# A change to a kernel

A Trainium2 kernel in Tile. Each change is traced through the code before it is run; then its result is given, and at the end why.

## The inputs

From the reference program:

~~~python
D_MODEL = 1024
BATCH = 1
SEQ = 1024
DEPTH = 2
HEAD_DIM = 64
ROT_DIM = HEAD_DIM // 4
ROPE_THETA = 500000.0
Q_BLOCK = 128
EPS = 1e-6
FOX_HEADS = D_MODEL // (2 * HEAD_DIM)
FOX_WIDTH = FOX_HEADS * HEAD_DIM
FOX_FGATE_BIAS = 3.0
DIFF_V_DIM = 2 * HEAD_DIM
DIFF_HEADS = D_MODEL // (2 * DIFF_V_DIM)
DIFF_WIDTH = DIFF_HEADS * DIFF_V_DIM
DSA_HEADS = D_MODEL // (2 * HEAD_DIM)
DSA_NOPE = HEAD_DIM - ROT_DIM
DSA_WIDTH = DSA_HEADS * HEAD_DIM
DSA_KV_RANK = 128
IDX_HEADS = 4
IDX_DIM = 64
IDX_TOPK_MAX = 256
SB_HEADS = D_MODEL // (2 * HEAD_DIM)
SB_WIDTH = SB_HEADS * HEAD_DIM
D_FF = 2816
CONV_WIDTH = 3
EVEN_SPLITS = (FOX_WIDTH, FOX_WIDTH, FOX_WIDTH, FOX_HEADS,
               DIFF_WIDTH, DIFF_WIDTH, DIFF_WIDTH)
ODD_SPLITS = (DSA_WIDTH, DSA_KV_RANK, ROT_DIM, IDX_HEADS * IDX_DIM, IDX_HEADS, IDX_DIM,
              SB_WIDTH, SB_WIDTH, SB_WIDTH)
EVEN_IN = sum(EVEN_SPLITS)
ODD_IN = sum(ODD_SPLITS)
N_EVEN = (DEPTH + 1) // 2
N_ODD = DEPTH // 2
def setup_inputs(seed: int = 0) -> dict:
    key = jax.random.key(seed)
    ks = jax.random.split(key, 24)
    f32 = jnp.float32
    def nrm(k, shape, scale):
        return jax.random.normal(k, shape, f32) * scale
    return {
        "x": nrm(ks[0], (BATCH, SEQ, D_MODEL), 1.0),
        "positions": jnp.broadcast_to(jnp.arange(SEQ, dtype=jnp.int32), (BATCH, SEQ)),
        "attn_norm": 1.0 + nrm(ks[1], (DEPTH, D_MODEL), 0.02),
        "ffn_norm": 1.0 + nrm(ks[2], (DEPTH, D_MODEL), 0.02),
        "final_norm": 1.0 + nrm(ks[3], (D_MODEL,), 0.02),
        "ev_w_in": nrm(ks[4], (N_EVEN, D_MODEL, EVEN_IN), D_MODEL ** -0.5),
        "ev_fgate_b": FOX_FGATE_BIAS + nrm(ks[5], (N_EVEN, FOX_HEADS), 0.1),
        "ev_lambda_q1": nrm(ks[6], (N_EVEN, HEAD_DIM), 0.1),
        "ev_lambda_k1": nrm(ks[7], (N_EVEN, HEAD_DIM), 0.1),
        "ev_lambda_q2": nrm(ks[8], (N_EVEN, HEAD_DIM), 0.1),
        "ev_lambda_k2": nrm(ks[9], (N_EVEN, HEAD_DIM), 0.1),
        "ev_subln": 1.0 + nrm(ks[10], (N_EVEN, DIFF_V_DIM), 0.02),
        "ev_w_out": nrm(ks[11], (N_EVEN, D_MODEL, D_MODEL), D_MODEL ** -0.5),
        "od_w_in": nrm(ks[12], (N_ODD, D_MODEL, ODD_IN), D_MODEL ** -0.5),
        "od_kv_norm": 1.0 + nrm(ks[13], (N_ODD, DSA_KV_RANK), 0.02),
        "od_w_uk": nrm(ks[14], (N_ODD, DSA_KV_RANK, DSA_HEADS, DSA_NOPE), DSA_KV_RANK ** -0.5),
        "od_w_uv": nrm(ks[15], (N_ODD, DSA_KV_RANK, DSA_HEADS, HEAD_DIM), DSA_KV_RANK ** -0.5),
        "od_w_out": nrm(ks[16], (N_ODD, D_MODEL, D_MODEL), D_MODEL ** -0.5),
        "ffn_w_in": nrm(ks[17], (DEPTH, D_MODEL, 2 * D_FF), D_MODEL ** -0.5),
        "ffn_conv_w": nrm(ks[18], (DEPTH, CONV_WIDTH, 2 * D_FF), CONV_WIDTH ** -0.5),
        "ffn_conv_b": nrm(ks[19], (DEPTH, 2 * D_FF), 0.02),
        "ffn_w_out": nrm(ks[20], (DEPTH, D_FF, D_MODEL), D_FF ** -0.5),
    }
def setup_inputs(seed=0):
    import zlib
    import numpy as np
    out = dict(_drawn_inputs(seed))
    spreads = {}
    factors = {'ffn_norm': 2.899,
     'final_norm': 8.975,
     'ev_fgate_b': 35.48,
     'ev_lambda_q1': 3.25,
     'ev_lambda_k2': 8.0,
     'ev_subln': 3.816,
     'od_kv_norm': 8.0,
     'ffn_conv_b': 2.997}
    for name, (base, spread) in spreads.items():
        noise = np.random.default_rng([zlib.crc32(name.encode()), seed]).standard_normal(out[name].shape)
        drawn = base * np.exp(spread * noise) if base else spread * noise
        out[name] = __import__('jax').numpy.asarray(drawn.astype(out[name].dtype))
    for name, factor in factors.items():
        out[name] = (out[name] * factor).astype(out[name].dtype)
    return out
~~~

## The kernel

This version passes the check below. Parts that the changes do not touch are left out, as marked.

~~~python
import math
from contextlib import ExitStack
import numpy as np
import concourse.bass as bass
import concourse.tile as tile
from concourse import mybir
F32 = mybir.dt.float32
# ... lines 8 to 13 stand in the diff
PSUM = bass.MemoryType.PSUM
DRAM = bass.MemoryType.DRAM
P = 128
D = 1024
S = 1024
NT = S // P
KT = D // P
HD = 64
ROT = 16
FF = 2816
NF = FF // P
# ... lines 25 to 31 stand in the diff
    def __init__(self, ctx, tc, A, out, dbg):
        self.tc, self.nc, self.A, self.out, self.dbg = tc, tc.nc, A, out, dbg
        self.ctx = ctx
        ep = ctx.enter_context
        self.cst = ep(tc.tile_pool(name="cst", bufs=1))
        self.ps = ep(tc.tile_pool(name="ps", bufs=1, space=PSUM))
        self.dr = ep(tc.tile_pool(name="dr", bufs=1, space=DRAM))
        self.hp = ep(tc.tile_pool(name="hp", bufs=1))
# ... lines 40 to 46 stand in the diff
        self.nc.tensor.matmul(out, lhsT, rhs, start=start, stop=stop, skip_group_check=True)
    def dump(self, name, ap_dst, src):
        if self.dbg is not None and name in self.dbg:
            self.nc.sync.dma_start(ap_dst(self.dbg[name]), src)
    def consts(self):
        nc, cst, A = self.nc, self.cst, self.A
        self.identf = cst.tile([P, P], F32, name="identf")
# ... lines 54 to 56 left out
        self.identb = cst.tile([P, P], BF16, name="identb")
        nc.vector.tensor_copy(self.identb, self.identf)
        self.zeros = cst.tile([P, P], F32, name="zeros")
        nc.gpsimd.memset(self.zeros, 0.0)
        self.ones = cst.tile([P, P], F32, name="ones")
        nc.gpsimd.memset(self.ones, 1.0)
# ... lines 63 to 66 left out
        for m, base in ((self.cmaskf, 0), (self.smask, -1)):
            nc.gpsimd.memset(m, 0.0)
            nc.gpsimd.affine_select(out=m, in_=m, compare_op=ALU.is_ge, fill=NEG, base=base,
                                    pattern=[[-1, P]], channel_multiplier=1)
        nc.vector.tensor_copy(self.cmask, self.cmaskf)
        self.g_attn = cst.tile([P, 2, KT], F32, name="g_attn")
        nc.sync.dma_start(self.g_attn, A["attn_norm"])
        self.g_ffn = cst.tile([P, 2, KT], F32, name="g_ffn")
        nc.sync.dma_start(self.g_ffn, A["ffn_norm"])
        self.convw = cst.tile([P, 2, 2 * NF, 4], F32, name="convw")
        nc.sync.dma_start(self.convw[:, :, :, 0:3], A["conv_w"])
        nc.sync.dma_start(self.convw[:, :, :, 3], A["conv_b"])
        self.kvn = cst.tile([P, 1], F32, name="kvn")
        nc.sync.dma_start(self.kvn, A["kv_norm"])
        self.subln = cst.tile([P, 1], F32, name="subln")
        nc.sync.dma_start(self.subln, A["subln"])
        self.fb = cst.tile([P, 8], F32, name="fb")
        nc.sync.dma_start(self.fb, A["fgate_b"].to_broadcast([P, 8]))
        with self.tc.tile_pool(name="ct", bufs=1) as ct:
            self.rope_tables(ct)
            self.lam(ct)
    def rope_tables(self, ct):
        nc, cst = self.nc, self.cst
        pos = ct.tile([P, NT], I32, name="pos")
        nc.sync.dma_start(pos, self.A["positions"])
# ... lines 92 to 101 left out
        c3 = float(np.float32(2 * math.pi - c1 - c2))
        magic = 12582912.0
        lim = 3.1415925
        for dst, turn, shift in ((self.sin, 0.0, 0.0), (self.cos, 0.25, math.pi / 2)):
            nc.vector.tensor_scalar(kk, ang, 1.0 / (2 * math.pi), turn, op0=ALU.mult, op1=ALU.add)
            nc.vector.tensor_scalar(kk, kk, magic, None, op0=ALU.add)
            nc.vector.tensor_scalar(kk, kk, magic, None, op0=ALU.subtract)
            nc.vector.scalar_tensor_tensor(dst, kk, -c1, ang, op0=ALU.mult, op1=ALU.add)
            nc.vector.scalar_tensor_tensor(dst, kk, -c2, dst, op0=ALU.mult, op1=ALU.add)
            nc.vector.scalar_tensor_tensor(dst, kk, -c3, dst, op0=ALU.mult, op1=ALU.add)
            if shift:
                nc.vector.tensor_scalar(dst, dst, shift, None, op0=ALU.add)
            nc.vector.tensor_scalar(dst, dst, -lim, lim, op0=ALU.max, op1=ALU.min)
            nc.scalar.activation(dst, dst, AF.Sin)
    def lam(self, ct):
        nc, cst = self.nc, self.cst
        lamq = ct.tile([P, 4, HD], F32, name="lamq")
        for i, n in enumerate(("lq1", "lk1", "lq2", "lk2")):
            nc.sync.dma_start(lamq[:, i], self.A[n].to_broadcast([P, HD]))
        pr = ct.tile([P, 2, HD], F32, name="lampr")
        sm = ct.tile([P, 2], F32, name="lamsm")
        for i in range(2):
            nc.vector.tensor_tensor(pr[:, i], lamq[:, 2 * i], lamq[:, 2 * i + 1], op=ALU.mult)
            nc.vector.tensor_reduce(sm[:, i:i + 1], pr[:, i], axis=AX.X, op=ALU.add)
        nc.scalar.activation(sm, sm, AF.Exp)
        self.neglam = cst.tile([P, 1], F32, name="neglam")
        nc.vector.tensor_tensor(self.neglam, sm[:, 1:2], sm[:, 0:1], op=ALU.subtract)
        nc.vector.tensor_scalar(self.neglam, self.neglam, -LAM_INIT, None, op0=ALU.add)
    def H(self, name):
        return self.hp.tile([P, KT, 512], F32R, name=name, tag="H", bufs=4)
    def lo(self, eng, dst, src, hi):
        getattr(self.nc, eng).tensor_tensor(dst, src, hi.bitcast(F32), op=ALU.subtract)
    def wunit(self, pool, src, shape, key, bufs, hi_eng="scalar", lo_eng="gpsimd"):
        nc = self.nc
        n = 1
        for s in shape:
            n *= s
        raw = pool.tile([P] + list(shape), F32, name=f"r{key}", tag=f"r{key}", bufs=bufs[0])
        nc.sync.dma_start(raw, src)
        hi = pool.tile([P] + list(shape), F32R, name=f"h{key}", tag=f"h{key}", bufs=bufs[1])
        lo = pool.tile([P] + list(shape), F32R, name=f"l{key}", tag=f"l{key}", bufs=bufs[2])
# ... lines 143 to 148 left out
    def mean_square(self, src, n, pool):
# ... lines 150 to 152 left out
        nc.scalar.activation(sq[:, :n], src, AF.Square, accum_out=ss)
        rs = pool.tile([P, 1], F32, name="rs", tag="rs", bufs=8)
        nc.vector.tensor_scalar(rs, ss, 1.0 / n, EPS, op0=ALU.mult, op1=ALU.add)
        nc.gpsimd.tensor_tensor(rs, rs, self.mhalf[:, 0:1], op=ALU.pow)
        return rs
    def norm_half(self, xt, g, pool, names):
        nc = self.nc
        xn = []
        for x in xt:
            rs = self.mean_square(x, D, pool)
            y = pool.tile([P, D], F32, name="xn", tag="y", bufs=5)
            nc.vector.tensor_scalar(y, x, rs, None, op0=ALU.mult)
            xn.append(y)
        hh, hl = self.H("hh" + names), self.H("hl" + names)
        for d in range(KT):
            t = self.psB()
            for j in range(4):
                nc.tensor.transpose(t[:, j * P:(j + 1) * P], xn[j][:, d * P:(d + 1) * P], self.identf)
            nc.scalar.activation(hh[:, d], t, AF.Copy, scale=g[:, d:d + 1])
            nc.vector.scalar_tensor_tensor(hl[:, d], t, g[:, d:d + 1], hh[:, d].bitcast(F32),
                                           op0=ALU.mult, op1=ALU.subtract)
        return hh, hl
    def three(self, out, sh, sl, mh, ml, start, stop):
        self.mm(out, sh, mh, start, False)
        self.mm(out, sh, ml, False, False)
        self.mm(out, sl, mh, False, stop)
# ... lines 179 to 183 left out
    def proj_tok(self, units, h, t, n):
# ... lines 185 to 188 left out
        for hi, lo in units:
            for j in range(hi.shape[1]):
# ... lines 191 to 193 left out
    def new_qk(self, pool, parity):
        return pool.tile([P, S], F32R, name="qs", tag="qs", bufs=4)
    def evac_q(self, ps, QA, QB, half):
        nc = self.nc
        c = slice(half * 512, half * 512 + 512)
        nc.scalar.activation(QA[0:64, c], ps[0:64], AF.Copy, scale=0.125)
        nc.scalar.activation(QB[64:128, c], ps[64:128], AF.Copy, scale=0.125)
        nc.vector.scalar_tensor_tensor(QA[64:128, c], ps[0:64], 0.125, QA[0:64, c].bitcast(F32),
                                       op0=ALU.mult, op1=ALU.subtract)
        nc.vector.scalar_tensor_tensor(QB[0:64, c], ps[64:128], 0.125, QB[64:128, c].bitcast(F32),
                                       op0=ALU.mult, op1=ALU.subtract)
    def evac_k(self, ps, KA, KB, KL, half):
        nc = self.nc
        c = slice(half * 512, half * 512 + 512)
        nc.scalar.activation(KA[0:64, c], ps[0:64], AF.Copy)
        nc.scalar.activation(KB[64:128, c], ps[64:128], AF.Copy)
        self.lo("vector", KL[0:64, c], ps[0:64], KA[0:64, c])
        self.lo("vector", KL[64:128, c], ps[64:128], KB[64:128, c])
    def dup_k(self, KA, KB):
        self.nc.sync.dma_start(KA[64:128].bitcast(F32), KA[0:64].bitcast(F32))
        self.nc.sync.dma_start(KB[0:64].bitcast(F32), KB[64:128].bitcast(F32))
# ... lines 215 to 234 stand in the diff
        nc = self.nc
        for half in range(2):
            o = self.psB()
            b0 = 4 * half
            nk = b0 + 4
            jobs = [[(j, 0)] for j in range(nk - 2)] + [[(nk - 2, 0), (nk - 1, 256)]]
            for job in jobs:
# ... lines 242 to 244 left out
                for j, off in job:
                    q0 = max(j, b0)
                    c = off
                    if j == nk - 1:
                        nc.tensor.transpose(t[:, c:c + P], self.zeros, self.identf)
# ... lines 250 to 254 left out
                    spans.append((j, off, c))
# ... lines 256 to 260 left out
                for j, a, z in spans:
                    ps = lhs(j)
                    for m, (st, which) in enumerate(ps):
                        self.mm(o[:, 512 - (z - a):512], st, (hi if which == "hi" else lo)[:, a:z],
                                j == 0 and m == 0, j == nk - 1 and m == len(ps) - 1)
            evac(half, o)
    def evac_head(self, pool, feat):
        nc = self.nc
        def f(half, o):
            t = pool.tile([P, 512], F32, name="oa", tag="oa", bufs=1)[0:HD]
            nc.scalar.activation(t, o[64:128], AF.Copy)
            t2 = pool.tile([P, 512], F32, name="ob", tag="ob", bufs=1)[0:HD]
            nc.vector.tensor_tensor(t2, o[0:64], t, op=ALU.add)
            nc.sync.dma_start(self.OT[half][feat:feat + HD], t2)
        return f
# ... lines 276 to 289 stand in the diff
    def rope(self, v, M, t, pool):
        nc = self.nc
        c = self.cos[:, t, None, :].to_broadcast([P, M, 8])
        s = self.sin[:, t, None, :].to_broadcast([P, M, 8])
        tm = pool.tile([P, 4, M, 8], F32, name="rp", tag=f"rp{M}", bufs=2)
        x1, x2 = v[:, :, 0:8], v[:, :, 8:16]
        nc.gpsimd.tensor_tensor(tm[:, 0], x1, c, op=ALU.mult)
# ... lines 297 to 299 left out
        nc.gpsimd.tensor_tensor(x1, tm[:, 0], tm[:, 1], op=ALU.subtract)
        nc.gpsimd.tensor_tensor(x2, tm[:, 2], tm[:, 3], op=ALU.add)
    def v_split(self, ps, V, t, heads):
        nc = self.nc
        for a in range(heads // 2):
            src = ps[:, a * P:(a + 1) * P].rearrange("p (h d) -> p h d", h=2)
# ... lines 306 to 309 left out
    def even_attn(self, h):
        nc, tc, A = self.nc, self.tc, self.A
        with ExitStack() as st:
            ep = st.enter_context
            wp = ep(tc.tile_pool(name="wp", bufs=1))
            qk = ep(tc.tile_pool(name="qk", bufs=1))
            vp = ep(tc.tile_pool(name="vp", bufs=1))
            pp = ep(tc.tile_pool(name="pp", bufs=1))
            pt = ep(tc.tile_pool(name="pt", bufs=1))
            WB = (2, 2, 2)
            def unit(src, shape):
                return self.wunit(wp, src, shape, "a", WB)
            V = []
            y = pp.tile([P, NT, 8], F32, name="fy")
            for g in range(2):
                n = 264 if g == 0 else 256
                us = [unit(A["w0v"][g, u, :, :, :n], [4, n]) for u in range(2)]
                vv = [self.new_v(vp) for _ in range(2)]
                for t in range(NT):
                    o = self.proj_tok(us, h, t, n)
                    self.v_split(o, vv, t, 4)
                    if g == 0:
                        nc.vector.tensor_tensor(y[:, t], o[:, 256:264], self.fb, op=ALU.add)
                V += vv
            e = pp.tile([P, NT, 8], F32, name="fe")
            a = pp.tile([P, NT, 8], F32, name="fa")
            nc.scalar.activation(a, y, AF.Abs)
            nc.scalar.activation(e, a, AF.Exp, scale=-1.0)
            nc.scalar.activation(e, e, AF.Ln, bias=1.0)
            nc.vector.scalar_tensor_tensor(e, y, 0.0, e, op0=ALU.min, op1=ALU.subtract)
            nc.vector.tensor_scalar(e, e, -1.0, None, op0=ALU.mult)
            nf = pp.tile([P, S], F32, name="nf", tag="nb", bufs=2)[0:8]
# ... lines 342 to 346 left out
            nrow = pp.tile([P, S], F32, name="nrow", tag="nb", bufs=2)[0:8]
            nc.vector.tensor_tensor_scan(nrow, self.ones[0:8, 0:1].to_broadcast([8, S]), nf, 0.0, ALU.mult, ALU.add)
            ndr = self.dr.tile([8, S], F32, name="ndr")
            nc.sync.dma_start(ndr, nrow)
            ccol = pp.tile([P, NT, 8], F32, name="ccol")
# ... lines 352 to 354 left out
            nc.scalar.activation(ccol.rearrange("p t h -> p (t h)"), t_[:, 0:64], AF.Copy, scale=-1.0)
            def proj_pair(c):
                QA, QB = (qk.tile([P, S], F32R, name="qs", tag="qs", bufs=3) for _ in range(2))
                KA, KB = (qk.tile([P, S], F32R, name="kh", tag="kh", bufs=3) for _ in range(2))
                KL = qk.tile([P, S], F32R, name="kl", tag="kl", bufs=2)
                wq = unit(A["w0t"][2 * c], [KT, P])
                for half in range(2):
                    self.evac_q(self.proj_T(wq, h[half]), QA, QB, half)
                wk = unit(A["w0t"][2 * c + 1], [KT, P])
                for half in range(2):
                    self.evac_k(self.proj_T(wk, h[half]), KA, KB, KL, half)
                self.dup_k(KA, KB)
                return (QA, KA, KL, slice(0, 64)), (QB, KB, KL, slice(64, 128))
            def fox(hd, stk):
                nb = pp.tile([P, S], F32, name="nb", tag="nb", bufs=2)
                nc.sync.dma_start(nb, ndr[hd:hd + 1].to_broadcast([P, S]))
                pr = []
                for i in range(NT):
                    n = P * (i + 1)
                    p = self.new_p(pp, i)
                    nc.gpsimd.tensor_scalar(p, nb[:, :n], ccol[:, i, hd:hd + 1], 1.0, op0=ALU.add, op1=ALU.mult)
                    s = self.scores(i, *stk, self.cmask)
                    p, l = self.softmax_rows(pp, i, s, (p, p))
                    r = pp.tile([P, 1], F32, name="rc", tag="rc", bufs=6)
                    nc.vector.reciprocal(r, l)
                    nc.gpsimd.tensor_scalar(p, p, r, 1.0, op0=ALU.mult, op1=ALU.mult)
                    pr.append(p)
                v = V[hd // 2]
                self.av(pt, pr, lambda j: [(v[:, j, hd % 2], "hi"), (v[:, j, hd % 2], "lo")],
                        self.evac_head(pt, hd * HD))
            def diff_proj(hd):
                QA, QB = (qk.tile([P, S], F32R, name="qs", tag="qs", bufs=3) for _ in range(2))
                KA, KB = (qk.tile([P, S], F32R, name="kh", tag="kh", bufs=3) for _ in range(2))
                KL = qk.tile([P, S], F32R, name="kl", tag="kl", bufs=2)
                us = [unit(A["w0d"][hd, u], [4, 256]) for u in range(2)]
                for half in range(2):
                    xs = []
                    for t in range(4 * half, 4 * half + 4):
# ... lines 393 to 395 left out
                        self.rope(x.rearrange("p (m d) -> p m d", d=HD), 4, t, pt)
                        xs.append(x)
                    for a in range(2):
# ... lines 399 to 403 left out
                        else:
                            self.evac_k(t_, KA, KB, KL, half)
                self.dup_k(KA, KB)
                return (QA, KA, KL, slice(0, 64)), (QB, KB, KL, slice(64, 128))
            def diff_v(g):
                us = [unit(A["w0dv"][g, u], [4, 256]) for u in range(2)]
                vh, vl = ([vp.tile([P, NT, 2, P], F32R, name="v", tag="v", bufs=4)[:, :, b] for b in range(1)]
                          for _ in range(2)) if False else (None, None)
                vv = [self.new_v(vp) for _ in range(2)]
# ... lines 413 to 418 left out
            def diff(hd, s1, s2, v):
                pr = []
                for i in range(NT):
                    p, l1 = self.softmax_rows(pp, i, self.scores(i, *s1, self.cmask), None)
                    n = P * (i + 1)
                    m2 = pp.tile([P, 1], F32, name="mx", tag="mx", bufs=6)
# ... lines 425 to 432 stand in the diff
                    nc.vector.reciprocal(r1, l1)
                    nc.vector.reciprocal(r2, l2)
                    nc.gpsimd.tensor_scalar(e2[:, :n], e2[:, :n], r2, self.neglam, op0=ALU.mult, op1=ALU.mult)
                    nc.vector.scalar_tensor_tensor(p, p, r1, e2[:, :n], op0=ALU.mult, op1=ALU.add)
                    pr.append(p)
                def evac(half, o):
# ... lines 439 to 443 left out
                    for t in range(4):
                        self.mm(m[:, t:t + 1], sq[:, t * P:(t + 1) * P], self.ones[:, 0:1], True, True)
                    rs = pt.tile([P, 4], F32, name="ors", tag="ors", bufs=2)
                    nc.vector.tensor_scalar(rs, m[:, 0:4], 1.0 / P, EPS, op0=ALU.mult, op1=ALU.add)
                    nc.gpsimd.tensor_tensor(rs, rs, self.mhalf[:, 0:4], op=ALU.pow)
                    b = self.psB()
                    for t in range(4):
                        dg = pt.tile([P, P], F32, name="dg", tag="dg", bufs=2)
                        nc.gpsimd.tensor_scalar(dg, self.identf, rs[:, t:t + 1], 1.0, op0=ALU.mult, op1=ALU.mult)
                        self.mm(b[:, t * P:(t + 1) * P], self.ones, dg, True, True)
# ... lines 454 to 475 left out
    def odd_attn(self, h):
        nc, tc, A = self.nc, self.tc, self.A
        with ExitStack() as st:
            ep = st.enter_context
            wp = ep(tc.tile_pool(name="wp", bufs=1))
            kv = ep(tc.tile_pool(name="kv", bufs=1))
            WB = (2, 2, 2)
            def unit(src, shape):
                return self.wunit(wp, src, shape, "a", WB)
            CH, CL = (kv.tile([P, S], F32R, name=n) for n in ("ch", "cl"))
            KR = kv.tile([HD, S], F32R, name="kr")
            nc.gpsimd.memset(KR.bitcast(F32), 0.0)
            sel = kv.tile([HD, P], F32R, name="sel")
# ... lines 489 to 492 left out
            iw = kv.tile([P, NT, 4], F32, name="iw")
            sc = [None, None] + [kv.tile([P, P * (i + 1)], F32, name=f"sc{i}") for i in range(2, NT)]
            with tc.tile_pool(name="ix", bufs=1) as ix:
                IQ = [ix.tile([P, S], F32R, name=f"iq{a}") for a in range(4)]
                IK = ix.tile([P, S], F32R, name="ik")
                IL = ix.tile([P, S], F32R, name="il")
                us = [self.wunit(ix, A["w1x"][u], [2, 468], "x", (1, 4, 4)) for u in range(4)]
                for half in range(2):
                    xs = []
                    for t in range(4 * half, 4 * half + 4):
                        o = self.proj_tok(us, h, t, 468)
                        x = ix.tile([P, 532], F32, name="xt", tag="xt", bufs=4)
                        nc.scalar.activation(x[:, 0:464], o[:, 0:464], AF.Copy)
                        nc.vector.tensor_scalar(iw[:, t], o[:, 464:468], 0.5, None, op0=ALU.mult)
                        self.rope(x[:, 0:320].rearrange("p (m d) -> p m d", d=HD), 5, t, ix)
# ... lines 508 to 511 left out
                        xs.append(x)
                    c = slice(half * 512, half * 512 + 512)
                    def tr(lo, hi, rows):
                        t_ = self.psB()
                        for t in range(4):
                            src = xs[t][:, lo:hi]
                            nc.tensor.transpose(t_[0:rows, t * P:(t + 1) * P], src, self.identf)
                        return t_
                    for a in range(2):
                        t_ = tr(a * P, (a + 1) * P, P)
# ... lines 522 to 535 left out
                    t_ = tr(320, 336, 16)
                    nc.scalar.activation(KR[0:16, c], t_[0:16], AF.Copy)
                    self.lo("vector", KR[32:48, c], t_[0:16], KR[0:16, c])
                    t_ = tr(336, 464, P)
                    nc.scalar.activation(CH[:, c], t_, AF.Copy, scale=self.kvn)
                    nc.vector.scalar_tensor_tensor(CL[:, c], t_, self.kvn, CH[:, c].bitcast(F32),
                                                   op0=ALU.mult, op1=ALU.subtract)
                for i in range(2, NT):
                    n = P * (i + 1)
                    nc.gpsimd.memset(sc[i][:, :n - P], 0.0)
                    nc.gpsimd.tensor_scalar(sc[i][:, n - P:], self.cmaskf, 1.0, 1.0, op0=ALU.mult, op1=ALU.mult)
                    for a in range(4):
# ... lines 548 to 554 stand in the diff
            qk = ep(tc.tile_pool(name="qk", bufs=1))
            vp = ep(tc.tile_pool(name="vp", bufs=1))
# ... lines 557 to 569 stand in the diff
                KL = qk.tile([P, S], F32R, name="kl", tag="kl", bufs=2)
                wq = unit(A["w1t"][2 * c], [KT, P])
                for half in range(2):
                    self.evac_q(self.proj_T(wq, h[half]), QA, QB, half)
                wk = unit(A["w1t"][2 * c + 1], [KT, P])
                for half in range(2):
                    self.evac_k(self.proj_T(wk, h[half]), KA, KB, KL, half)
                self.dup_k(KA, KB)
                return (QA, KA, KL, slice(0, 64)), (QB, KB, KL, slice(64, 128))
            def new_v():
                return vp.tile([P, NT, 2, P], F32R, name="v", tag="v", bufs=2)
            def new_p(i):
                return pp.tile([P, P * (i + 1)], F32, name=f"p{i}", tag=f"p{i}", bufs=1)
            def sv(g):
                us = [unit(A["w1v"][g, u], [4, 256]) for u in range(2)]
                vv = [new_v() for _ in range(2)]
                for t in range(NT):
                    self.v_split(self.proj_tok(us, h, t, 256), vv, t, 4)
                return vv
            def stick(hd, stk, v):
                pr = []
# ... lines 591 to 608 stand in the diff
            V = sv(0)
# ... lines 610 to 618 stand in the diff
                    nxt = proj_pair(c + 1)
# ... lines 620 to 628 stand in the diff
            self.lo("vector", UL[:, :, 16:64], uk, UH[:, :, 16:64])
            uvr = wp.tile([P, 1, 512], F32, name="uvr", tag="ra", bufs=2)
            nc.sync.dma_start(uvr, A["w_uv"])
            uv = [kv.tile([P, 1, 512], F32R, name=n) for n in ("uvh", "uvl")]
            nc.scalar.activation(uv[0], uvr, AF.Copy)
            self.lo("gpsimd", uv[1], uvr, uv[0])
            def dsa_v(g):
                vv = [new_v() for _ in range(2)]
# ... lines 637 to 643 left out
            def dsa_q(g):
                us = [unit(A["w1c"][g, u], [4, 256]) for u in range(2)]
                cq = []
                for t in range(NT):
                    o = self.proj_tok(us, h, t, 256)
                    if t % 4 == 0:
                        x = pp.tile([P, S], F32, name="cq", tag="t1", bufs=2)
                        cq.append(x.rearrange("p (t m) -> p t m", t=4))
                    x = cq[t // 4][:, t % 4]
                    nc.scalar.activation(x, o, AF.Copy)
                    self.rope(x.rearrange("p (m d) -> p m d", d=HD), 4, t, pt)
                return cq
            def dsa_pair(c, cq):
                QA, QB = (qk.tile([P, S], F32R, name="qs", tag="qs", bufs=3) for _ in range(2))
                KA, KB = (qk.tile([P, S], F32R, name="kh", tag="kh", bufs=3) for _ in range(2))
                KL = qk.tile([P, S], F32R, name="kl", tag="kl", bufs=2)
                a = c % 2
                for half in range(2):
# ... lines 662 to 667 left out
                    uh = UH[:, 2 * c:2 * c + 2].rearrange("p a d -> p (a d)")
                    ul = UL[:, 2 * c:2 * c + 2].rearrange("p a d -> p (a d)")
                    self.three(o, uh, ul, CH[:, s], CL[:, s], True, False)
                    self.mm(o, sel, KR[:, s], False, True)
                    self.evac_k(o, KA, KB, KL, half)
                self.dup_k(KA, KB)
                return (QA, KA, KL, slice(0, 64)), (QB, KB, KL, slice(64, 128))
            def dsa(hd, stk, v):
                pr = []
# ... lines 677 to 690 stand in the diff
                    nc.gpsimd.tensor_scalar(p, p, r, 1.0, op0=ALU.mult, op1=ALU.mult)
                    pr.append(p)
                self.av(pt, pr, lambda j: [(v[:, j, hd % 2], "hi"), (v[:, j, hd % 2], "lo")],
                        self.evac_head(pt, hd * HD))
            V = dsa_v(0)
            cq = dsa_q(0)
            nxt = dsa_pair(0, cq)
            for c in range(4):
                A_, B_ = nxt
                v = V[c % 2]
                dsa(2 * c, A_, v)
                if c == 1:
                    cq = dsa_q(1)
                if c < 3:
                    nxt = dsa_pair(c + 1, cq)
# ... lines 706 to 711 stand in the diff
        with tc.tile_pool(name="op", bufs=1) as op:
            ws = [self.wunit(op, w[k], [D], "o", (2, KT, KT)) for k in range(KT)]
            for half in range(2):
                oh, ol = self.H("oh"), self.H("ol")
                for k in range(KT):
                    r = op.tile([P, 512], F32, name="or", tag="or", bufs=2)
                    nc.sync.dma_start(r, self.OT[half][k * P:(k + 1) * P])
                    nc.scalar.activation(oh[:, k], r, AF.Copy)
                    self.lo("vector", ol[:, k], r, oh[:, k])
                for t in range(4):
                    x = X[4 * half + t]
                    nc.sync.dma_start(x, xsrc[4 * half + t])
                    c = slice(t * P, (t + 1) * P)
                    for n in range(2):
# ... lines 726 to 729 left out
                        nc.vector.tensor_tensor(x[:, m], x[:, m], o, op=ALU.add)
                    self.dump("xa%d" % self.layer, lambda d, t=t, half=half: d[4 * half + t], x)
                hs.append(self.norm_half(X[4 * half:4 * half + 4], g, ypool, "f"))
        return hs
    def ffn(self, h, X, wi, wo, cw, yp):
        nc, tc = self.nc, self.tc
        G = 2
        with tc.tile_pool(name="ff", bufs=1) as fp:
            acts = {}
            def up(f):
                ys = []
# ... lines 741 to 747 stand in the diff
                            self.three(o, w[0][:, k], w[1][:, k], h[half][0][:, k], h[half][1][:, k], k == 0, k == KT - 1)
                    ci = f + part * NF
                    c = cw[:, ci]
                    y = yp.tile([P, S], F32, name="yc", tag="y", bufs=5)
                    nc.scalar.activation(y, u, AF.Identity, bias=c[:, 3:4], scale=c[:, 2:3])
                    nc.vector.scalar_tensor_tensor(y[:, 1:], u[:, :S - 1], c[:, 1:2], y[:, 1:], op0=ALU.mult, op1=ALU.add)
                    nc.vector.scalar_tensor_tensor(y[:, 2:], u[:, :S - 2], c[:, 0:1], y[:, 2:], op0=ALU.mult, op1=ALU.add)
                    ys.append(y)
# ... lines 756 to 758 left out
                ah = fp.tile([P, S], F32R, name="ah", tag="ah", bufs=2 * G)
                al = fp.tile([P, S], F32R, name="al", tag="al", bufs=2 * G)
# ... lines 761 to 763 left out
            def down(fs):
                ws = [self.wunit(fp, wo[f], [D], "w", (2, G + 1, G + 1)) for f in fs]
                for t in range(NT):
                    c = slice(t * P, (t + 1) * P)
                    for n in range(2):
                        o = self.psB()
                        m = slice(n * 512, n * 512 + 512)
                        for a, f in enumerate(fs):
                            self.three(o, acts[f][0][:, c], acts[f][1][:, c], ws[a][0][:, m], ws[a][1][:, m],
                                       a == 0, a == len(fs) - 1)
                        nc.vector.tensor_tensor(X[t][:, m], X[t][:, m], o, op=ALU.add)
            groups = [list(range(g, min(g + G, NF))) for g in range(0, NF, G)]
            for a, fs in enumerate(groups):
                for f in fs:
                    up(f)
# ... lines 779 to 785 stand in the diff
        with tc.tile_pool(name="n0", bufs=1) as n0:
            h = []
            for half in range(2):
                xt = []
                for t in range(4):
# ... lines 791 to 799 stand in the diff
            else:
                self.odd_attn(h)
            if stop == ("attn", layer):
                return
            with tc.tile_pool(name="xp", bufs=1) as xp, tc.tile_pool(name="yp", bufs=1) as yp:
                X = [xp.tile([P, D], F32, name=f"x{t}") for t in range(NT)]
                h = self.out_proj(A[f"wo{layer}"], xsrc, X, self.g_ffn[:, layer], yp)
                if stop == ("proj", layer):
                    return
                self.ffn(h, X, A["wi"][layer], A["wd"][layer], self.convw[:, layer], yp)
                if layer == 0:
                    h = []
                    for half in range(2):
                        h.append(self.norm_half(X[4 * half:4 * half + 4], self.g_attn[:, 1], yp, "b"))
                    for t in range(NT):
                        nc.sync.dma_start(xd[t], X[t])
                        self.dump("xf0", lambda d, t=t: d[t], X[t])
                    xsrc = xd
                    if stop == ("ffn", layer):
                        return
                else:
                    gf = yp.tile([P, D], F32, name="gf")
                    nc.sync.dma_start(gf, A["final_norm"].to_broadcast([P, D]))
                    for t in range(NT):
                        rs = self.mean_square(X[t], D, yp)
# ... lines 825 to 833 stand in the diff
        w = w[:, c0:c1]
        return w.reshape(KT // kt, kt, P, c1 - c0).transpose(0, 2, 1, 3)
    o = {}
    o["x"] = a["x"][0].reshape(NT, P, D)
    o["positions"] = a["positions"][0].reshape(NT, P).T
    for k in ("attn_norm", "ffn_norm"):
        o[k] = a[k].reshape(2, KT, P).transpose(2, 0, 1)
# ... lines 841 to 844 left out
    for s, k in (("lq1", "q1"), ("lk1", "k1"), ("lq2", "q2"), ("lk2", "k2")):
        o[s] = a["ev_lambda_" + k].reshape(1, HD)
# ... lines 847 to 871 left out
def kernel(**inputs):
# ... lines 873 to 875 left out
    arrays, A = {}, {}
    for k, v in layout(inputs).items():
        arrays[f"in_{k}_dram"] = v
        A[k] = nc.dram_tensor(f"in_{k}_dram", v.shape, mybir.dt.from_np(v.dtype), kind="ExternalInput").ap()
    out = nc.dram_tensor("out_0_dram", (NT, P, D), F32, kind="ExternalOutput").ap()
    with tile.TileContext(nc) as tc:
        build(tc, A, out)
    r = run_bass_kernel_spmd(nc, [arrays], core_ids=[0])
    return r.results[0]["out_0_dram"].reshape(1, S, D)
~~~

## The check

Each version is built for the chip and then run in the instruction-level simulator with its race detector on. The run must end, and the outputs must be finite and agree with the reference within bounds. A version can fail by a data race, a semaphore race, a deadlock, NaN or inf, wrong values, a read of memory that it has not written, or a refusal by the build. The simulator fills memory that was never written with NaN and refuses most reads of bytes that still belong to an earlier tile. Tile gives a tile its slot at its first write; tiles of one tag take their slots in the order in which the code first writes them, while other ready work may be reordered; a deadlock over slots is found when the kernel is built.

## Change 1, to the kernel above

~~~diff
--- before.py
+++ after.py
@@ -8,6 +8,7 @@
 F32R = mybir.dt.float32r
 BF16 = mybir.dt.bfloat16
 I32 = mybir.dt.int32
+U32 = mybir.dt.uint32
 AF = mybir.ActivationFunctionType
 ALU = mybir.AluOpType
 AX = mybir.AxisListType
@@ -25,7 +26,6 @@
 EPS = 1e-6
 TOPK = 256
 NEG = -1.0e30
-USED = -3.0e38
 LAM_INIT = 0.8 - 0.6 * math.exp(-0.3 * 0)
 INV_FREQ = [float(np.float32(500000.0) ** np.float32(-2.0 * j / ROT)) for j in range(ROT // 2)]
 class Net:
@@ -40,7 +40,7 @@
         self.n = 0
         self.consts()
     def psS(self):
-        return self.ps.tile([P, 2, 512], F32, name="psS", tag="S", bufs=2)
+        return self.ps.tile([P, S], F32, name="psS", tag="S", bufs=2)
     def psB(self):
         return self.ps.tile([P, 512], F32, name="psB", tag="B", bufs=4)
     def mm(self, out, lhsT, rhs, start, stop):
@@ -215,20 +215,15 @@
     def scores(self, i, Q, KH, KL, r, mask):
         n = P * (i + 1)
         s = self.psS()
-        nb, w = (1, max(n, 256)) if n <= 512 else (2, n // 2)
         q = slice(i * P, (i + 1) * P)
-        for b in range(nb):
-            last = mask is None or b < nb - 1
-            self.mm(s[:, b, :w], Q[:, q], KH[:, b * w:b * w + w], True, False)
-            self.mm(s[:, b, :w], Q[r, q], KL[r, b * w:b * w + w], False, last)
+        for c in range(0, n, 512):
+            w = max(min(512, n - c), 256)
+            last = mask is None or c + 512 < n
+            self.mm(s[:, c:c + w], Q[:, q], KH[:, c:c + w], True, False)
+            self.mm(s[:, c:c + w], Q[r, q], KL[r, c:c + w], False, last)
         if mask is not None:
-            e = n // nb
-            self.mm(s[:, nb - 1, e - P:e], self.identb, mask, False, True)
-        return s[:, :nb, :n // nb]
-    def rows(self, t, i):
-        n = P * (i + 1)
-        nb = 1 if n <= 512 else 2
-        return t[:, :n].rearrange("p (b w) -> p b w", b=nb)
+            self.mm(s[:, n - P:n], self.identb, mask, False, True)
+        return s[:, :n]
     def new_p(self, pool, i):
         return pool.tile([P, P * (i + 1)], F32, name=f"p{i}", tag=f"p{i}", bufs=2 if i < 4 else 1)
     def av(self, pt, pr, lhs, evac):
@@ -276,14 +271,14 @@
     def softmax_rows(self, pool, i, s, bias, tag=""):
         nc = self.nc
         p = self.new_p(pool, i) if bias is None or not isinstance(bias, tuple) else bias[0]
-        pv = self.rows(p, i)
+        pv = p
         m = pool.tile([P, 1], F32, name="mx", tag="mx", bufs=6)
         l = pool.tile([P, 1], F32, name="sm", tag="sm", bufs=6)
         if bias is None:
-            nc.vector.tensor_reduce(m, s, axis=AX.XY, op=ALU.max, negate=True)
+            nc.vector.tensor_reduce(m, s, axis=AX.X, op=ALU.max, negate=True)
             nc.scalar.activation(pv, s, AF.Exp, bias=m, scale=1.0, accum_out=l)
         else:
-            b = self.rows(bias[1], i)
+            b = bias[1]
             nc.vector.tensor_tensor_reduce(pv, s, b, -1.0, 3.0e38, ALU.add, ALU.min, m)
             nc.scalar.activation(pv, pv, AF.Exp, bias=m, scale=-1.0, accum_out=l)
         return p, l
@@ -425,8 +420,8 @@
                     l2 = pp.tile([P, 1], F32, name="sm", tag="sm", bufs=6)
                     s = self.scores(i, *s2, self.cmask)
                     e2 = pp.tile([P, S], F32, name="e2", tag="nb", bufs=2)
-                    ev = self.rows(e2, i)
-                    nc.vector.tensor_reduce(m2, s, axis=AX.XY, op=ALU.max, negate=True)
+                    ev = e2[:, :n]
+                    nc.vector.tensor_reduce(m2, s, axis=AX.X, op=ALU.max, negate=True)
                     nc.scalar.activation(ev, s, AF.Exp, bias=m2, scale=1.0, accum_out=l2)
                     r1 = pp.tile([P, 1], F32, name="rc", tag="rc", bufs=6)
                     r2 = pp.tile([P, 1], F32, name="rd", tag="rd", bufs=6)
@@ -548,7 +543,7 @@
                         r = slice(0, 64) if a % 2 == 0 else slice(64, 128)
                         s = self.scores(i, IQ[a], IK, IL, r, None)
                         rl = ix.tile([P, S], F32, name="rl", tag="rl", bufs=2)
-                        rv = self.rows(rl, i)
+                        rv = rl[:, :n]
                         nc.scalar.activation(rv, s, AF.Relu)
                         nc.vector.scalar_tensor_tensor(sc[i], rl[:, :n], iw[:, i, a:a + 1], sc[i],
                                                        op0=ALU.mult, op1=ALU.add)
@@ -557,13 +552,9 @@
             pp = ep(tc.tile_pool(name="pp", bufs=1))
             pt = ep(tc.tile_pool(name="pt", bufs=1))
             MB = sc
-            def topk(i):
-                n = P * (i + 1)
-                m8 = kv.tile([P, 8], F32, name="m8", tag="m8", bufs=2)
-                for r in range(TOPK // 8):
-                    nc.vector.max(m8, sc[i])
-                    nc.vector.match_replace(sc[i], m8, sc[i], USED)
-                nc.vector.tensor_scalar(MB[i], sc[i], -2.0e38, NEG, op0=ALU.is_gt, op1=ALU.mult)
+            todo = iter(self.topk(kv, sc, pp))
+            def step():
+                next(todo, None)
             def proj_pair(c):
                 QA, QB = (qk.tile([P, S], F32R, name="qs", tag="qs", bufs=3) for _ in range(2))
                 KA, KB = (qk.tile([P, S], F32R, name="kh", tag="kh", bufs=3) for _ in range(2))
@@ -591,18 +582,13 @@
                 for i in range(NT):
                     n = P * (i + 1)
                     s = self.scores(i, *stk, self.smask)
+                    p = new_p(i)
                     t1 = pp.tile([P, S], F32, name="t1", tag="t1", bufs=2)
-                    tv = self.rows(t1, i)
-                    nc.scalar.activation(tv, s, AF.Abs)
-                    nc.scalar.activation(t1[:, :n], t1[:, :n], AF.Exp, scale=-1.0)
-                    nc.scalar.activation(t1[:, :n], t1[:, :n], AF.Ln, bias=1.0)
-                    nc.vector.scalar_tensor_tensor(tv, s, 0.0, tv, op0=ALU.max, op1=ALU.add)
-                    p = new_p(i)
-                    nc.vector.tensor_tensor_scan(p[:, ::-1], self.ones[:, 0:1].to_broadcast([P, n]), t1[:, :n][:, ::-1],
-                                                 0.0, ALU.mult, ALU.add)
-                    pv = self.rows(p, i)
-                    nc.vector.tensor_tensor(pv, s, pv, op=ALU.subtract)
-                    nc.scalar.activation(p, p, AF.Exp)
+                    nc.scalar.activation(p, s, AF.Sigmoid)
+                    nc.scalar.activation(s, s, AF.Sigmoid, scale=-1.0)
+                    nc.vector.tensor_tensor_scan(t1[:, :n][:, ::-1], s[:, ::-1], self.zeros[:, 0:1].to_broadcast([P, n]),
+                                                 1.0, ALU.mult, ALU.add)
+                    nc.gpsimd.tensor_tensor(p[:, :n - 1], p[:, :n - 1], t1[:, 1:n], op=ALU.mult)
                     pr.append(p)
                 self.av(pt, pr, lambda j: [(v[:, j, hd % 2], "hi"), (v[:, j, hd % 2], "lo")],
                         self.evac_head(pt, 512 + hd * HD))
@@ -610,9 +596,6 @@
             nxt = proj_pair(0)
             for c in range(4):
                 A_, B_ = nxt
-                if c < 3:
-                    topk(2 * c + 2)
-                    topk(2 * c + 3)
                 v = V[c % 2]
                 stick(2 * c, A_, v)
                 if c < 3:
@@ -620,9 +603,11 @@
                 stick(2 * c + 1, B_, v)
                 if c == 1:
                     V = sv(1)
+            for _ in todo:
+                pass
             uk = wp.tile([P, 8, 48], F32, name="uk", tag="ra", bufs=2)
             nc.sync.dma_start(uk, A["w_uk"])
-            UH, UL = (kv.tile([P, 8, HD], F32R, name=n) for n in ("uh", "ul"))
+            UH, UL = (kv.tile([P, 8, HD], F32R, name=n, tag=t, bufs=1) for n, t in (("uh", "jv"), ("ul", "js")))
             for u in (UH, UL):
                 nc.gpsimd.memset(u.bitcast(F32), 0.0)
             nc.scalar.activation(UH[:, :, 16:64], uk, AF.Copy)
@@ -677,14 +662,14 @@
                 for i in range(NT):
                     p = new_p(i)
                     s = self.scores(i, *stk, self.cmask if i < 2 else None)
-                    pv = self.rows(p, i)
+                    pv = p
                     m = pp.tile([P, 1], F32, name="mx", tag="mx", bufs=6)
                     l = pp.tile([P, 1], F32, name="sm", tag="sm", bufs=6)
                     if i < 2:
-                        nc.vector.tensor_reduce(m, s, axis=AX.XY, op=ALU.max, negate=True)
+                        nc.vector.tensor_reduce(m, s, axis=AX.X, op=ALU.max, negate=True)
                         nc.scalar.activation(pv, s, AF.Exp, bias=m, scale=1.0, accum_out=l)
                     else:
-                        nc.vector.tensor_tensor_reduce(pv, s, self.rows(MB[i], i), -1.0, 3.0e38, ALU.add, ALU.min, m)
+                        nc.vector.tensor_tensor_reduce(pv, s, MB[i], -1.0, 3.0e38, ALU.add, ALU.min, m)
                         nc.scalar.activation(pv, pv, AF.Exp, bias=m, scale=-1.0, accum_out=l)
                     r = pp.tile([P, 1], F32, name="rc", tag="rc", bufs=6)
                     nc.vector.reciprocal(r, l)
@@ -706,6 +691,66 @@
                 dsa(2 * c + 1, B_, v)
                 if c == 1:
                     V = dsa_v(1)
+    def topk(self, pool, sc, tmp):
+        nc = self.nc
+        groups = [("vector", [3, 5, 6]), ("scalar", [2, 4, 7])]
+        G = []
+        for eng, blocks in groups:
+            k = len(blocks)
+            T, M, C, Y = (pool.tile([P, k], U32, name=f"{n}_{eng}") for n in "TMCY")
+            cnt = pool.tile([P, k], F32, name=f"cnt_{eng}")
+            need = pool.tile([P, k], F32, name=f"need_{eng}")
+            nc.gpsimd.memset(T, 0)
+            for j, i in enumerate(blocks):
+                nc.gpsimd.memset(need[:, j:j + 1], float(TOPK if eng == "vector" else 2 * TOPK - P * (i + 1)))
+            G.append((eng, blocks, T, M, C, Y, cnt, need))
+        def count(eng, x, t, out, op):
+            n = x.shape[1]
+            if eng == "vector":
+                j = pool.tile([P, S], BF16, name="jv", tag="jv", bufs=1)
+                nc.vector.tensor_scalar(j[:, :n], x, t, 0.0, op0=op, op1=ALU.add, accum_out=out)
+            else:
+                j = pool.tile([P, S], BF16, name="js", tag="js", bufs=1)
+                nc.scalar.activation(j[:, :n], x, AF.Sign, bias=t, scale=1.0, accum_out=out)
+        for b in range(31, -1, -1):
+            for eng, blocks, T, M, C, Y, cnt, need in G:
+                flip = 0x80000000 if eng == "scalar" else 0
+                if b == 31:
+                    nc.gpsimd.memset(C.bitcast(F32), 0.0)
+                else:
+                    nc.vector.scalar_tensor_tensor(C, T, 1 << b, M, op0=ALU.bitwise_or, op1=ALU.bitwise_xor)
+                for j, i in enumerate(blocks):
+                    count(eng, sc[i], C.bitcast(F32)[:, j:j + 1], cnt[:, j:j + 1], ALU.is_ge)
+                nc.vector.tensor_tensor(Y, cnt, need, op=ALU.is_ge)
+                nc.vector.scalar_tensor_tensor(T, Y, b, T, op0=ALU.logical_shift_left, op1=ALU.bitwise_or)
+                if b == 31:
+                    nc.vector.tensor_scalar(M.bitcast(I32), T.bitcast(I32), 31, -1, op0=ALU.arith_shift_right, op1=ALU.bitwise_xor)
+                    nc.vector.tensor_scalar(M, M, 0x80000000, flip, op0=ALU.bitwise_or, op1=ALU.bitwise_xor)
+            yield
+        for eng, blocks, T, M, C, Y, cnt, need in G:
+            Cf = C.bitcast(F32)
+            if eng == "scalar":
+                nc.vector.tensor_scalar(M, M, 0x80000000, None, op0=ALU.bitwise_xor)
+                nc.vector.tensor_tensor(C, T, M, op=ALU.bitwise_xor)
+                for j, i in enumerate(blocks):
+                    count("vector", sc[i], Cf[:, j:j + 1], cnt[:, j:j + 1], ALU.is_gt)
+                nc.vector.tensor_scalar(Y, cnt, float(TOPK), None, op0=ALU.is_ge)
+                nc.gpsimd.tensor_tensor(T, T, Y, op=ALU.add)
+            nc.vector.tensor_tensor(C, T, M, op=ALU.bitwise_xor)
+            yield
+            for j, i in enumerate(blocks):
+                n = P * (i + 1)
+                v = Cf[:, j:j + 1]
+                count("vector", sc[i], v, cnt[:, j:j + 1], ALU.is_gt)
+                nc.vector.tensor_scalar(cnt[:, j:j + 1], cnt[:, j:j + 1], -1.0, float(TOPK), op0=ALU.mult, op1=ALU.add)
+                e = pool.tile([P, S], BF16, name="te", tag="jv", bufs=1)[:, :n]
+                nc.vector.tensor_scalar(e, sc[i], v, None, op0=ALU.is_equal)
+                r = tmp.tile([P, S], F32, name="tr", tag="t1", bufs=2)[:, :n]
+                nc.vector.tensor_tensor_scan(r, self.ones[:, 0:1].to_broadcast([P, n]), e, 0.0, ALU.mult, ALU.add)
+                nc.vector.scalar_tensor_tensor(e, r, cnt[:, j:j + 1], e, op0=ALU.is_le, op1=ALU.mult)
+                nc.vector.scalar_tensor_tensor(sc[i], sc[i], v, e, op0=ALU.is_gt, op1=ALU.add)
+                nc.vector.tensor_scalar(sc[i], sc[i], 1.0, -NEG, op0=ALU.subtract, op1=ALU.mult)
+                yield
     def out_proj(self, w, xsrc, X, g, ypool):
         nc, tc = self.nc, self.tc
         hs = []
@@ -741,7 +786,7 @@
                 for part in range(2):
                     idx = 2 * f + part
                     w = self.wunit(fp, wi[idx], [KT, P], "i", (2, 2, 2))
-                    u = self.psS().rearrange("p a b -> p (a b)")
+                    u = self.psS()
                     for half in range(2):
                         o = u[:, half * 512:half * 512 + 512]
                         for k in range(KT):
@@ -779,7 +824,7 @@
                 if a:
                     down(groups[a - 1])
             down(groups[-1])
-    def run(self, stop=None):
+    def run(self, stop=None, first=0):
         nc, tc, A = self.nc, self.tc, self.A
         self.OT = [self.dr.tile([D, 512], F32, name=f"ot{i}") for i in range(2)]
         xd = self.dr.tile([NT, P, D], F32, name="xd")
@@ -791,9 +836,9 @@
                     x = n0.tile([P, D], F32, name="x0", tag="x0", bufs=5)
                     nc.sync.dma_start(x, A["x"][4 * half + t])
                     xt.append(x)
-                h.append(self.norm_half(xt, self.g_attn[:, 0], n0, "a"))
+                h.append(self.norm_half(xt, self.g_attn[:, first], n0, "a"))
         xsrc = A["x"]
-        for layer in range(2):
+        for layer in range(first, 2):
             self.layer = layer
             if layer == 0:
                 self.even_attn(h)
@@ -825,9 +870,9 @@
                         y = yp.tile([P, D], F32, name="yo", tag="y", bufs=5)
                         nc.vector.scalar_tensor_tensor(y, X[t], rs, gf, op0=ALU.mult, op1=ALU.mult)
                         nc.sync.dma_start(self.out[t], y)
-def build(tc, A, out, dbg=None, stop=None):
+def build(tc, A, out, dbg=None, stop=None, first=0):
     with ExitStack() as ctx:
-        Net(ctx, tc, A, out, dbg).run(stop)
+        Net(ctx, tc, A, out, dbg).run(stop, first)
 def layout(i):
     a = {k: np.asarray(v) for k, v in i.items()}
     def cols(w, c0, c1, kt):
~~~

### Trace

1. Hunks in order.
- `U32` added; `USED` removed.
- `psS` goes from `[P, 2, 512]` to `[P, S]` fp32, tag "S", two banks per slot as before.
- `scores` cuts at 512-column boundaries, returns `s[:, :n]`; `rows` removed.
- `softmax_rows`, `diff`, indexer loop, `dsa`: flat 2-D views, `AX.X` for `AX.XY`.
- Old `topk` (max / match_replace) replaced by generator `todo`; `step` defined.
- `stick`: Sigmoid into `p`, Sigmoid in place on PSUM `s`, reversed product scan into `t1`, GpSimd multiply.
- `topk` calls leave the c loop; `for _ in todo` drains the generator after it.
- `UH`, `UL` move to tags "jv", "js" in `kv`.
- New `topk`: tiles T, M, C, Y (U32), cnt, need; junk tiles "jv", "js"; `r` on tag "t1".
- `ffn`: `u = self.psS()` without rearrange.
- `first=0` argument in `run` and `build`; the default keeps both layers.

2. `scores`. Does a matmul cross a bank or read past S? i=0: n=128, c=0, w=256, bank 0; mask on 0:128. i=4: n=640; c=0, w=512; c=512, w=256, columns 512:768, bank 1, KH read to 768 of 1024; mask on 512:640. i=7: c=512, w=512, mask on 896:1024. Each bank opens with its own `start=True`, and the mask matmul adds in the bank just opened. All 1024 columns of KH and KL come from `evac_k` on both halves and `dup_k`. Every output stays inside one bank.

3. Flat views. `p` is `[P, n]` and `s` is `[P, n]`; `bias[1]` in `fox` is `p`; `MB[i]` is `[P, P*(i+1)]`. Shapes agree and `AX.X` covers the whole row. No printed `self.rows` call remains. The Trainium skill (ScalarE: Activation LUTs) gives a PSUM free size up to 4K, so 1024 columns over two banks fit.

4. `stick` values. The old weight at j is exp(s_j − Σ_{k≥j} softplus(s_k)) = σ(s_j)·Π_{k>j} σ(−s_k). The new scan, read with the old call's form (state·data0 + data1), gives t1[j] = Π_{k≥j} σ(−s_k) from initial 1.0. Then `p[:, :n - 1]` times `t1[:, 1:n]` matches. Column n−1 is masked for every row by `smask` (base −1), so σ(−1e30) = 0 there and σ(+1e30) = 1 in the product. The in-place write to `s` is fp32, legal for ScalarE in PSUM; the scan has one PSUM input; the GpSimd multiply touches only SBUF. The next `scores` on that slot starts with `start=True`, so the overwritten data does no harm.

5. Order of `topk`. No printed line calls `step`; the generator runs wholly in `for _ in todo`, before `dsa` reads `MB`. First writes: T and `need` by memset; C by memset at b=31; Y, cnt at b=31; M at the end of b=31, before b=30 reads it. Nothing is read unwritten.

6. Vector group bisection. b=31: C=0.0, cnt = #(x ≥ 0), Y = 1 if cnt ≥ 256, T = Y<<31. M = (T>>31 arithmetic) xor −1, or 0x80000000: 0x80000000 when Y=1, 0xFFFFFFFF when Y=0. This is the ordered-integer map of floats; T ends as the key of the 256th largest value. With Y=0, b=30: key 0x40000000, C = 0xBFFFFFFF, about −2.0, finite. Masked entries at −1e30 lie below every threshold that matters, since block 2 already has at least 257 unmasked keys per row.

7. Can the 256th value be exactly 0? `sc` sums iw·relu(s) over four heads; all four relus are 0 for about 1 key in 16, giving an exact 0. A row reaches threshold 0 when #(x>0) < 256 ≤ #(x≥0). For block 3 (385 to 512 keys) and block 4 (513 to 640 keys) with mixed-sign `iw` this occurs on some of 128 rows. Vector group then: T=0x80000000, later candidates are positive, down to subnormals; compared exactly they give Y=0 and v=+0.0, ties then cut by the rank scan. The Trainium skill does not say whether the compare flushes subnormals.

8. Scalar group. Sign(x − t) sums to gt − lt, `need` = 512 − n. With gt+eq+lt = n the test is 2·gt + eq ≥ 512. With v the true 256th value: t<v gives gt ≥ 256, true; t>v gives gt+eq ≤ 255, false; t=v is either. So T ends at key(v) or key(v)−1. The correction counts gt(T) ≥ 256 and adds 1, an exact U32 add on GpSimd. `flip` makes C = −t; at b=31 C=0.0 serves both. For v=0 with Y=0 at b=31: all lower bits set, T=0x7FFFFFFF, unflipped M=0xFFFFFFFF, C=0x80000000 = −0.0. gt(−0.0) < 256, so no add, v=−0.0, and `is_equal` matches the zeros. That edge holds. A positive candidate with all exponent bits set needs a threshold beyond 1e38 accepted, a negative one a threshold below −1e38 refused; no count does either, so no NaN pattern arises.

9. Final mask. cnt = 256 − gt; `e` keeps the first cnt ties by running rank `r` (fp32, 0/1 inputs exact in bf16); (gt + e − 1)·1e30 is 0 for kept and −1e30 for dropped, the same as the old `MB`. Slots: `count` takes "jv", finishes, then `te` takes it; `tr` takes "t1" after the last `stick`. `UH` and `UL` are 8·64·4 = 2048 B, equal to `[P, S]` bf16, and are written after the last junk tile. No holder waits on a later tile, so no slot cycle forms. Space change is a few hundred bytes.

10. Operand legality in `topk`. `scalar_tensor_tensor(C, T, 1 << b, M, bitwise_or, bitwise_xor)` and the shift with `b` need raw-bit immediates. The Trainium skill (DVE: scalar operands, raw-bit mode, write accounting and state across instructions) states that in bit-vector mode an immediate is a raw pattern and shifts are exact. `0x80000000` is a valid U32 pattern; `-1` is applied on an I32 view. Comparisons write 0/1 to U32 outside that mode, and no instruction mixes bitwise with arithmetic ops. Whether the builder accepts bitwise `scalar_tensor_tensor` with integer immediates, and `AF.Sign` with an accumulator, the Trainium skill does not say. ScalarE results `cnt` are read by VectorE through Tile's dependencies.

11. Weighing. No printed line gives a fault certain on every schedule. The possible ones rank: a refusal of the bitwise forms in step 10, met first at build; then wrong values from subnormal thresholds at zero ties or Sigmoid error in the 1024-long product. The riskiest new access is the in-place Sigmoid on PSUM `s` and its reversed read by the scan, closed by Tile's ordering on that tile and by `start=True` on the slot's next use. The forecast is a pass.

Verdict before the run: it passes the check (chance of passing: 62 in 100).

### Result

The version passed the check.

## Why change 1 passed

A near version deadlocked:

~~~text
DeadlockException: Deadlock detected!
Tile js_15839 (needed by I-15840, InstActivation from kernel.py::714) is waiting for a slot of tag 'js' (without tag= or offset=, a tile's tag is its name) of pool 'kv' (bufs=1); all of that tag's slots are held by ul_15409.
Tile jv_15828 (needed by I-15829, InstTensorScalarPtr from kernel.py::711) is waiting for a slot of tag 'jv' (without tag= or offset=, a tile's tag is its name) of pool 'kv' (bufs=1); all of that tag's slots are held by uh_15408.
Tile psS_16526 (needed by I-16527, InstMatmult from kernel.py::47) is waiting for a slot of tag 'S' of pool 'ps' (bufs=2); all of that tag's slots are held by psS_16504, psS_16515.
[cut]
~~~

From that version to this one:

~~~diff
--- before.py
+++ after.py
@@ -604,4 +604,6 @@
                 if c == 1:
                     V = sv(1)
+            for _ in todo:
+                pass
             uk = wp.tile([P, 8, 48], F32, name="uk", tag="ra", bufs=2)
             nc.sync.dma_start(uk, A["w_uk"])
@@ -679,6 +681,4 @@
             cq = dsa_q(0)
             nxt = dsa_pair(0, cq)
-            for _ in todo:
-                pass
             for c in range(4):
                 A_, B_ = nxt
~~~

The weakest place is the reuse of two one-slot tags. `UH` and `UL` are moved to tags "jv" and "js" of pool `kv` with `bufs=1`, the same tags as the junk tiles in `count` and the tile `te`. Tiles of one tag are first written in code order, and a slot is freed only after its tile's last access.

Here `for _ in todo` runs before the memsets on `UH` and `UL`. Every junk tile is written and released first, and the two weight tiles then hold the slots until the last `dsa_pair`.

In the near version that loop stands after `nxt = dsa_pair(0, cq)`, so `UH` and `UL` take the slots first. The message names this: js_15839 waits on a slot held by ul_15409, and jv_15828 on one held by uh_15408. The holders are still read by the later `dsa_pair(c + 1, cq)` calls. Those likely wait for q/k slots held up by `dsa`, which needs `MB` from the blocked `topk`. The line on psS_16526 fits this, but the message is cut. The same move also keeps `tr` ahead of the two `cq` tiles of `dsa_q(0)`, which in the near version take both "t1" slots first; the printed part of the message does not name that tag.

The rule comes from the message and the code. Tile found that cycle at build, so no program existed. The pass settles nothing about the chip.

The trace in hindsight. The forecast was right. Step 9 decided it: `UH` and `UL` (8·64·4 = 2048 B) are written after the last junk tile, resting on step 5's placement of `for _ in todo`. Step 8 is false in its zero case. At b=0 the candidate key 0x7FFFFFFF xor the flipped M, 0x7FFFFFFF, gives C=+0.0, the same test as at b=31, so Y is 0 again and T cannot end the bisection at 0x7FFFFFFF. With exact compares T ends at 0x7FFFFFFE, the correction finds gt ≥ 256 and adds 1, and v=−0.0 follows, so the step's conclusion stands.

The result settles step 10's doubt: the builder accepts the bitwise forms and `AF.Sign` with an accumulator. On the subnormal-tie and Sigmoid doubts it shows only that the outputs stayed within bounds for these inputs in the simulator; the chip was not run.

Step 2's full coverage of KH and KL rests on left-out lines for `IK` and `IL`. Step 4's scan form was inferred from the old call. Step 11 named the in-place Sigmoid as riskiest; the near run points to the shared tags.

To carry over. When a long-lived tile is moved onto a `bufs=1` tag shared with scratch tiles, check that every scratch tile of that tag on which the long-lived tile's later accesses depend is written, in code order, before the long-lived tile's first write. With a generator, its tiles are written where it is drained, not where it is created.
